# A change to a kernel

A Trainium2 kernel in raw Bass. Each change is traced through the code before it is run; then its result is given, and at the end why.

## The inputs

From the reference program:

~~~python
D_MODEL = 1024
BATCH = 1
SEQ = 512
DEPTH = 2
GRID_W = 64
CTX_LEN = 256
N_Q_HEADS = 8
N_KV_HEADS = 2
Q_PER_KV = N_Q_HEADS // N_KV_HEADS
HEAD_DIM = 64
WINDOW = 128
ATTN_BLOCK = WINDOW
ROPE_THETA = 10000.0
FNET_GROUPS = 4
FNET_GROUP_DIM = 128
ATTN_WIDTH = N_Q_HEADS * HEAD_DIM
KV_WIDTH = N_KV_HEADS * HEAD_DIM
FNET_WIDTH = FNET_GROUPS * FNET_GROUP_DIM
AB_IN_WIDTH = ATTN_WIDTH + 2 * KV_WIDTH + FNET_WIDTH
AB_OUT_WIDTH = ATTN_WIDTH + FNET_WIDTH
SGU_GROUPS = 8
SGU_GROUP_DIM = 128
SGU_WIDTH = SGU_GROUPS * SGU_GROUP_DIM
SGU_CHUNK = 128
PEER_HEADS = 8
PEER_NKEYS = 128
PEER_TOPK = 16
PEER_KEY_DIM = 256
PEER_EXPERTS = PEER_NKEYS * PEER_NKEYS
PEER_BLOCK = 128
N_MOD = 6
N_EVEN = (DEPTH + 1) // 2
N_ODD = DEPTH // 2
RMS_EPS = 1e-6
NEG_INF = -1e30
kernel_name = "hybrid_dit_swa_fnet_sgu_peer"
_drawn_inputs = setup_inputs
def setup_inputs(seed: int = 0) -> dict:
    key = jax.random.key(seed)
    ks = jax.random.split(key, 21)
    D = D_MODEL
    def nrm(k, shape, s):
        return jax.random.normal(k, shape, jnp.float32) * s
    return {
        "x": nrm(ks[0], (BATCH, SEQ, D), 1.0),
        "c": nrm(ks[1], (BATCH, D), 1.0),
        "ctx": nrm(ks[2], (BATCH, CTX_LEN, D), 1.0),
        "c_ctx": nrm(ks[3], (D,), 1.0),
        "ada_w": nrm(ks[4], (DEPTH, D, N_MOD * D), 0.3 * D ** -0.5),
        "ada_b": nrm(ks[5], (DEPTH, N_MOD * D), 0.02),
        "norm_mix_w": 1.0 + nrm(ks[6], (DEPTH, D), 0.02),
        "norm_ffn_w": 1.0 + nrm(ks[7], (DEPTH, D), 0.02),
        "ab_w_in": nrm(ks[8], (N_EVEN, D, AB_IN_WIDTH), D ** -0.5),
        "ab_w_out": nrm(ks[9], (N_EVEN, AB_OUT_WIDTH, D), AB_OUT_WIDTH ** -0.5),
        "attn_sink": nrm(ks[10], (N_EVEN, N_Q_HEADS), 0.5),
        "gs_w_in": nrm(ks[11], (N_ODD, D, 2 * SGU_WIDTH), D ** -0.5),
        "gs_norm_w": 1.0 + nrm(ks[12], (N_ODD, SGU_WIDTH), 0.02),
        "gs_w_s": nrm(ks[13], (N_ODD, SGU_GROUPS, SGU_CHUNK, SGU_CHUNK), SGU_CHUNK ** -0.5),
        "gs_b_s": 1.0 + nrm(ks[14], (N_ODD, SGU_GROUPS, SGU_CHUNK), 0.1),
        "gs_w_out": nrm(ks[15], (N_ODD, SGU_WIDTH, D), SGU_WIDTH ** -0.5),
        "peer_w_q": nrm(ks[16], (DEPTH, D, PEER_HEADS * PEER_KEY_DIM), D ** -0.5),
        "peer_keys": nrm(ks[17], (DEPTH, PEER_HEADS, 2, PEER_NKEYS, PEER_KEY_DIM // 2), (PEER_KEY_DIM // 2) ** -0.5),
        "peer_u": nrm(ks[18], (DEPTH, PEER_EXPERTS, D), D ** -0.5),
        "peer_v": nrm(ks[19], (DEPTH, PEER_EXPERTS, D), 1.0),
        "norm_out_w": 1.0 + nrm(ks[20], (D,), 0.02),
    }
def setup_inputs(seed=0):
    import zlib
    import numpy as np
    out = dict(_drawn_inputs(seed))
    spreads = {}
    factors = {'ctx': 3.51,
     'c_ctx': 2.764,
     'norm_mix_w': 5.601,
     'attn_sink': 8.0,
     'gs_norm_w': 8.0,
     'gs_b_s': 3.606,
     'norm_out_w': 2.95}
    for name, (base, spread) in spreads.items():
        noise = np.random.default_rng([zlib.crc32(name.encode()), seed]).standard_normal(out[name].shape)
        drawn = base * np.exp(spread * noise) if base else spread * noise
        out[name] = __import__('jax').numpy.asarray(drawn.astype(out[name].dtype))
    for name, factor in factors.items():
        out[name] = (out[name] * factor).astype(out[name].dtype)
    return out
~~~

## The kernel

This version passes the check below. Parts that the changes do not touch are left out, as marked.

~~~python
from contextlib import ExitStack
import numpy as np
import concourse.bass as bass
from concourse import mybir
F32 = mybir.dt.float32
F32R = mybir.dt.float32r
BF16 = mybir.dt.bfloat16
U32 = mybir.dt.uint32
ALU = mybir.AluOpType
ACT = mybir.ActivationFunctionType
AX = mybir.AxisListType
P = 128
D = 1024
KD = D // P
SEQ = 512
NB = SEQ // P
CTX = 256
NCB = CTX // P
DEPTH = 2
N_MOD = 6
HEADS, KV_HEADS, HEAD_DIM = 8, 2, 64
Q_PER_KV = HEADS // KV_HEADS
SCALE = HEAD_DIM ** -0.5
GRID_W = 64
THETA = 10000.0
FG = 4
SGU_G = 8
PH, NKEYS, TOPK = 8, 128, 16
HS = 2 * PH
HK = PH * TOPK
TG = 8
FETCHED = 2
PICKED = FETCHED * P
DENSE = SEQ - PICKED
CANDS = 80
EPS = 1e-6
NEG = -1e30
KEYS = 3 * P + CTX
SH_M, SC_M, G_M, SH_F, SC_F, G_F = range(N_MOD)
ROW_C, ROW_CCTX, ROW_MIX, ROW_FFN, ROW_OUT, ROW_SGU = 0, 8, 16, 32, 48, 56
SMALL_ROWS = 64
ADA_ROWS = N_MOD * KD
class Lay:
    def __init__(self, nc, tag, at, size):
        self.nc, self.tag, self.at, self.end = nc, tag, at, at + size
    def sb(self, name, shape, dt=F32):
        size = mybir.dt.size(dt)
        for n in shape[1:]:
            size *= n
        got = self.nc.alloc_sbuf_tensor_at(f"{self.tag}_{name}", shape, dt, offset=self.at)
        self.at += -(-size // 32) * 32
        assert self.at <= self.end, (name, self.at, self.end)
        return got
class Room:
    def __init__(self, nc, tag):
        self.nc, self.tag, self.stack, self.sems = nc, tag, ExitStack(), []
    def __enter__(self):
        self.stack.__enter__()
        return self
    def __exit__(self, *a):
        said = self.stack.__exit__(*a)
        if self.sems:
            self.nc.clear_and_free_semaphores(self.sems)
            self.nc.all_engine_barrier()
        return said
    def sb(self, name, shape, dt=F32):
        return self.stack.enter_context(self.nc.sbuf_tensor(f"{self.tag}_{name}", shape, dt))
    def ps(self, name, shape, dt=F32):
        return self.stack.enter_context(self.nc.psum_tensor(f"{self.tag}_{name}", shape, dt))
    def sem(self, name):
        self.sems.append(self.nc.alloc_semaphore(f"{self.tag}_{name}"))
        return self.sems[-1]
    def block(self):
        return self.stack.enter_context(self.nc.Block())
def preload(r, sp, ring, w):
    s = r.sem("ahead")
    for j in range(2):
        sp.dma_start(ring[j][:, :, :], w[j]).then_inc(s, 16)
    sp.wait_ge(s, 32)
def f32(ap):
    return ap.bitcast(F32)
def three_passes(nc, out, w_hi, w_lo, x_hi, x_lo, first, last):
    nc.tensor.matmul(out, w_hi, x_hi, start=first, stop=False)
    nc.tensor.matmul(out, w_hi, x_lo, start=False, stop=False)
    return nc.tensor.matmul(out, w_lo, x_hi, start=False, stop=last)
def load_phase(nc, t, xT, small, ada, ident, also):
    with Room(nc, "ada") as r:
        Q = 4
        QK = KD // Q
        PAIR = P // 2
# ... lines 91 to 110 left out
        VECTORS = DEPTH * N_MOD
        def strip(v, j):
            return t["ada_tiles"][bass.ds(v, 1), :, j * QK:(j + 1) * QK, :].rearrange("o p k n -> (o p) k n")
        def walk(engine, body):
            body(0, 0)
            body(1, 1)
            with engine.Fori(1, VECTORS // 2) as it:
                for u in range(2):
                    body(it * 2 + u, u)
# ... lines 120 to 142 left out
            def columns(v):
                pe.wait_ge(s_flat, v + 3)
                pe.wait_ge(s_out, v + 1)
                for m in range(KD):
                    mm = nc.tensor.matmul(cols[:, 2 * m:2 * m + 2], flat[:, m * P:(m + 1) * P],
                                          ident[:, 0:P:PAIR], start=True, stop=True)
                mm.then_inc(s_cols, 1)
# ... lines 150 to 172 left out
            def split_hi(v, j):
                act.wait_ge(s_in[j], v * 16 + 16)
                act.wait_ge(s_mm, v * Q + (j + 1))
                act.activation(w_hi[j][:, :, :], raw[j][:, :, :], ACT.Copy).then_inc(s_hi, 1)
            def take(v, u):
                act.wait_ge(s_mm, v * Q + 2 * Q)
                act.wait_ge(s_cols, v + 1)
                act.activation(flat[:, 0:512], out[u][0][:, :], ACT.Copy)
                act.activation(flat[:, 512:D], out[u][1][:, :], ACT.Copy).then_inc(s_flat, 1)
            def vector(v, u):
                for j in range(Q - 1):
                    split_hi(v, j)
                if u == 1 or not isinstance(v, int):
                    take(v - 1, 1 - u)
                split_hi(v, Q - 1)
# ... lines 188 to 201 left out
            def split_lo(v, j):
                dve.wait_ge(s_hi, v * Q + (j + 1))
                nc.vector.tensor_tensor(w_lo[j][:, :, :], raw[j][:, :, :], f32(w_hi[j][:, :, :]),
                                        ALU.subtract).then_inc(s_lo, 1)
            def take(v):
                dve.wait_ge(s_cols, v + 2)
                at = bass.ds(v * KD, KD)
                got = cols[:, 0:2 * KD].rearrange("p (m c) -> p c m", c=2)
                nc.vector.tensor_tensor(ada[:, 0, at], got[:, 0, :], bias[:, at], ALU.add)
                nc.vector.tensor_tensor(ada[:, 1, at], got[:, 1, :], bias[:, at], ALU.add).then_inc(s_out, 1)
            def low_halves(v):
                for j in range(Q):
                    split_lo(v, j)
                    if j == 1 and not (isinstance(v, int) and v < 2):
                        take(v - 2)
# ... lines 217 to 219 left out
def norm_phase(nc, tag, src, n, weight, shift, scale, hi, lo, ones, eps, plain=None, ring=None, next_w=None, halves=None):
    with Room(nc, tag) as r:
# ... lines 222 to 224 left out
        S = 4
# ... lines 226 to 233 left out
            def _(sp):
                preload(r, sp, ring, next_w)
        @block.tensor
        def _(pe):
            for i in range(KD // 2):
                pe.wait_ge(s_pair, i + 1)
                mm = nc.tensor.matmul(total[:, 0:n], ones[:, :], square[:, 2 * i, :],
                                      start=(i == 0), stop=(i == KD // 2 - 1))
            mm.then_inc(s_sum, 1)
# ... lines 243 to 304 left out
def gemm_phase(nc, tag, ring, w, tiles, hi, lo, n, take_act=None, take_dve=None, also=()):
    with Room(nc, tag) as r:
# ... lines 307 to 328 left out
        def take(engine, body, q, j):
            t = q * 2 + j
            engine.wait_ge(s_mm, t + 3)
            body(t, out[j][:, 0:n]).then_inc(s_out, 1)
        def split_hi(q, j):
            nc.scalar.wait_ge(s_in[j], q * 16 + 16)
            nc.scalar.wait_ge(s_mm, q * 2 + j + 1)
            nc.scalar.activation(w_hi[j][:, :, :], raw[j][:, :, :], ACT.Copy).then_inc(s_hi, 1)
        def split_lo(q, j):
            nc.vector.wait_ge(s_hi, q * 2 + j + 1)
            nc.vector.tensor_tensor(w_lo[j][:, :, :], raw[j][:, :, :], f32(w_hi[j][:, :, :]),
                                    ALU.subtract).then_inc(s_lo, 1)
        def walk(engine, split, body):
            if body:
# ... lines 343 to 357 left out
        def _(act):
            walk(act, split_hi, take_act)
        @block.vector
        def _(dve):
            walk(dve, split_lo, take_dve)
        @block.tensor
        def _(pe):
            pe.sem_inc(s_mm, 2)
            with pe.Fori(0, tiles // 2) as it:
                for j in range(2):
                    t = it * 2 + j
                    pe.wait_ge(s_lo, t + 1)
                    pe.wait_ge(s_out, t + 1)
                    for k in range(KD):
                        mm = three_passes(nc, out[j][:, 0:n], w_hi[j][:, k, :], w_lo[j][:, k, :],
                                          hi[:, k, :], lo[:, k, :], k == 0, k == KD - 1)
                    mm.then_inc(s_mm, 1)
def residual(nc, xT, gate):
    def take(t, ps):
        x = xT[:, bass.ds(t, 1), :].rearrange("p o n -> p (o n)")
        return nc.vector.scalar_tensor_tensor(out=x, in0=ps, scalar=gate[:, bass.ds(t, 1)], in1=x,
                                              op0=ALU.mult, op1=ALU.add)
    return take
def rope_phase(nc, qkT, swap, cos, sin):
    with Room(nc, "rope") as r:
# ... lines 383 to 387 left out
        def _(pe):
            for m in range(5):
                if m >= 2:
                    pe.wait_ge(s_sin, m - 1)
                nc.tensor.matmul(ps[m % 2][:, :], swap[:, :], qkT[:, m, 0:SEQ], start=True, stop=True).then_inc(s_mm, 1)
        @block.vector
        def _(dve):
            for m in range(5):
                dve.wait_ge(s_mm, m + 1)
                if m >= 2:
                    dve.wait_ge(s_add, m - 1)
                nc.vector.tensor_tensor(turned[m % 2][:, :], ps[m % 2][:, :], sin[:, :], ALU.mult).then_inc(s_sin, 1)
                nc.vector.tensor_tensor(qkT[:, m, 0:SEQ], qkT[:, m, 0:SEQ], cos[:, :], ALU.mult).then_inc(s_cos, 1)
                dve.wait_ge(s_sin, m + 1)
                dve.wait_ge(s_cos, m + 1)
                nc.vector.tensor_tensor(qkT[:, m, 0:SEQ], qkT[:, m, 0:SEQ], turned[m % 2][:, :],
                                        ALU.add).then_inc(s_add, 1)
def attention_phase(nc, t, qkT, kcT, vT, vcT, ident, hi, lo, tables):
    with Room(nc, "attn") as r:
# ... lines 407 to 414 left out
        ps_t = r.ps("ps_t", [P, 2, 512])
# ... lines 416 to 421 left out
        def spans(n):
            return [(b, {n - 1: 0, n: None, n + 1: 1}[b]) for b in (n - 1, n, n + 1) if 0 <= b < NB]
        @block.sync
        def _(sp):
            sp.dma_start(mask[:, :, :], t["band_mask"]).then_inc(q["in"], 16)
            sp.dma_start(sink[:, :], t["attn_sink"].partition_broadcast(P)).then_inc(q["in"], 16)
            chan, seq_c, seq_s = tables
            sp.dma_start(chan[:, :], t["dft_chan"]).then_inc(q["dft"], 16)
            sp.dma_start(seq_c[:, :, :], t["dft_cos"]).then_inc(q["dft"], 16)
            sp.dma_start(seq_s[:, :, :], t["dft_msin"]).then_inc(q["dft"], 16)
            sp.wait_ge(q["dft"], 48)
        @block.tensor
        def _(pe):
# ... lines 435 to 438 left out
            def scores(u):
                n, g, j = units[u]
                if u >= 2:
                    pe.wait_ge(q["sc"], u - 1)
                    pe.wait_ge(q["ctx"], u - 1)
                h = slice(g * 64, g * 64 + 64)
                lhs = qkT[h, j, n * P:(n + 1) * P]
                first, width = spans(n)[0][0], len(spans(n)) * P
                nc.tensor.matmul(ps_s[u % 2][:, 0, 0:width], lhs, qkT[h, 4, first * P:first * P + width],
                                 start=True, stop=True)
                nc.tensor.matmul(ps_s[u % 2][:, 1, 0:CTX], lhs, kcT[h, :], start=True, stop=True).then_inc(q["s"], 1)
            def turn(u):
                n, g, j = units[u]
                pe.wait_ge(q["norm"], u + 1)
                if u == 0:
                    pe.wait_ge(q["v"], 1)
                else:
                    pe.wait_ge(q["pt"], u)
                blocks = len(spans(n)) + NCB
                for b in range(blocks):
                    mm = nc.tensor.transpose(ps_t[:, b // 4, (b % 4) * P:(b % 4 + 1) * P],
                                             prob[u % 2][:, b * P:(b + 1) * P], ident[:, :])
                mm.then_inc(q["tr"], 1)
            def values(u):
                n, g, _ = units[u]
                pe.wait_ge(q["pt"], u + 1)
                w = u // Q_PER_KV
                if w >= 1:
                    pe.wait_ge(q["olo"], w)
                blocks = [b for b, _ in spans(n)] + [NB + c for c in range(NCB)]
                for i, b in enumerate(blocks):
                    mm = nc.tensor.matmul(ps_o[g * 64:g * 64 + 64, :], v[:, b, g * 64:g * 64 + 64],
                                          pT[w % 2][:, i, :, :].rearrange("p j n -> p (j n)"),
                                          start=(i == 0), stop=(i == len(blocks) - 1))
                mm.then_inc(q["pv"], 1)
# ... lines 474 to 482 left out
        def evacuate(act, u):
            n, g, j = units[u]
            w = u // Q_PER_KV
            act.wait_ge(q["tr"], u + 1)
            if j == 0 and w >= 2:
                act.wait_ge(q["pv"], w - 1)
            blocks = len(spans(n)) + NCB
            for b0, b1 in ((0, 4), (4, blocks)):
                if b1 > b0:
                    last = act.activation(pT[w % 2][:, b0:b1, j, :],
                                          ps_t[:, b0 // 4, 0:(b1 - b0) * P].rearrange("p (b n) -> p b n", n=P), ACT.Copy)
            last.then_inc(q["pt"], 1)
        def high_half(act, w):
            n, g, _ = units[w * Q_PER_KV]
            act.wait_ge(q["pv"], w + 1)
            hs = slice(g * 64, g * 64 + 64)
            act.activation(hi[hs, 0:Q_PER_KV, n * P:(n + 1) * P],
                           ps_o[hs, :].rearrange("p (j n) -> p j n", n=P), ACT.Copy).then_inc(q["ohi"], 1)
        @block.scalar
        def _(act):
            def context(u):
                c = len(spans(units[u][0])) * P
                act.wait_ge(q["s"], u + 1)
                if u >= 2:
                    act.wait_ge(q["exp"], 2 * (u - 1))
                act.activation(s_sb[u % 2][:, c:c + CTX], ps_s[u % 2][:, 1, 0:CTX], ACT.Copy).then_inc(q["ctx"], 1)
            def exponentials(u):
                n, g, j = units[u]
                c = len(spans(n)) * P
                act.wait_ge(q["nm"], u + 1)
                if u >= 2:
                    act.wait_ge(q["tr"], u - 1)
                st = stat[:, u % 2, :]
                h = g * Q_PER_KV + j
                act.activation(prob[u % 2][:, 0:c + CTX], s_sb[u % 2][:, 0:c + CTX], ACT.Exp, bias=st[:, 1:2],
                               scale=SCALE, accum_out=st[:, 2:3]).then_inc(q["exp"], 1)
                act.activation(st[:, 3:4], sink[:, h:h + 1], ACT.Exp, bias=st[:, 1:2]).then_inc(q["exp"], 1)
            context(0)
# ... lines 521 to 531 left out
        def _(dve):
            dve.wait_ge(q["vt"], 1)
            nc.vector.tensor_copy(v[:, 0:4, :], ps_t[:, 0, :].rearrange("p (b n) -> p b n", n=P))
            nc.vector.tensor_copy(v[:, 4:6, :], ps_t[:, 1, 0:2 * P].rearrange("p (b n) -> p b n", n=P)).then_inc(q["v"], 1)
            dve.wait_ge(q["in"], 32)
            done = [0]
            def low_half(w):
                n, g, _ = units[w * Q_PER_KV]
                dve.wait_ge(q["ohi"], w + 1)
                hs = slice(g * 64, g * 64 + 64)
                nc.vector.tensor_tensor(lo[hs, 0:Q_PER_KV, n * P:(n + 1) * P],
                                        ps_o[hs, :].rearrange("p (j n) -> p j n", n=P),
                                        f32(hi[hs, 0:Q_PER_KV, n * P:(n + 1) * P]), ALU.subtract).then_inc(q["olo"], 1)
            def front(u):
                n, g, j = units[u]
# ... lines 547 to 552 left out
                for i, (b, side) in enumerate(spans(n)):
# ... lines 554 to 556 left out
                    else:
                        last = nc.vector.tensor_tensor(s_sb[u % 2][:, part], ps_s[u % 2][:, 0, part], mask[:, side, :],
                                                       ALU.add)
                    last.then_inc(q["mx"], 1)
                    done[0] += 1
                dve.wait_ge(q["mx"], done[0])
# ... lines 563 to 571 left out
            def back(u):
                n, g, j = units[u]
                st = stat[:, u % 2, :]
                c = len(spans(n)) * P
                dve.wait_ge(q["exp"], 2 * (u + 1))
                nc.vector.tensor_tensor(st[:, 5:6], st[:, 2:3], st[:, 3:4], ALU.add).then_inc(q["den"], 1)
                dve.wait_ge(q["den"], u + 1)
                nc.vector.reciprocal(st[:, 6:7], st[:, 5:6]).then_inc(q["rec"], 1)
                dve.wait_ge(q["rec"], u + 1)
                nc.vector.tensor_scalar(prob[u % 2][:, 0:c + CTX], prob[u % 2][:, 0:c + CTX], st[:, 6:7], None,
                                        ALU.mult).then_inc(q["norm"], 1)
# ... lines 583 to 590 left out
def fourier_phase(nc, t, fT, tables, hi, lo, ring):
    with Room(nc, "fft") as r:
# ... lines 593 to 599 left out
        def _(sp):
            preload(r, sp, ring, t["w_ab_out"])
        @block.tensor
        def _(pe):
            def first(g):
                if g >= 2:
                    pe.wait_ge(s_mid, g - 1)
                for b in range(NB):
                    mm = nc.tensor.matmul(ps_a[g % 2][:, b // 2, (b % 2) * 256:(b % 2 + 1) * 256],
                                          fT[:, g, b * P:(b + 1) * P], chan[:, :], start=True, stop=True)
                mm.then_inc(s_a, 1)
# ... lines 611 to 623 left out
        def _(act):
            for g in range(FG):
                act.wait_ge(s_y, g + 1)
                act.activation(hi[:, 4 + g, :], ps_y[g % 2][:, :], ACT.Copy).then_inc(s_hi, 1)
        @block.vector
        def _(dve):
            def low(g):
                dve.wait_ge(s_hi, g + 1)
                nc.vector.tensor_tensor(lo[:, 4 + g, :], ps_y[g % 2][:, :], f32(hi[:, 4 + g, :]),
                                        ALU.subtract).then_inc(s_lo, 1)
            for g in range(FG):
                dve.wait_ge(s_a, g + 1)
# ... lines 636 to 642 left out
def sgu_phase(nc, t, zT, small, ident, eps, hi, lo, ring):
    with Room(nc, "sgu") as r:
# ... lines 645 to 651 left out
        ps_t = [r.ps(f"ps_t{j}", [P, 2, 512]) for j in range(2)]
# ... lines 653 to 657 left out
        def _(sp):
            sp.dma_start(ws[:, :, :], t["sgu_wT"]).then_inc(q["in"], 16)
            sp.dma_start(bs[:, :], t["gs_b_s"].partition_broadcast(P)).then_inc(q["in"], 16)
            preload(r, sp, ring, t["w_gs_out"])
# ... lines 662 to 680 left out
        def _(act):
            for b in range(NB):
                act.wait_ge(q["v"], b + 1)
                if b >= 1:
                    act.wait_ge(q["sq"], b)
                act.activation(square[:, :], v[b][:, :], ACT.Square, accum_out=stat[:, b, 0:1]).then_inc(q["sq"], 1)
                act.wait_ge(q["sq"], b + 1)
                act.activation(stat[:, b, 1:2], stat[:, b, 0:1], ACT.Sqrt, bias=eps[:, 0:1],
                               scale=1.0 / D).then_inc(q["std"], 1)
            for g in range(SGU_G):
                act.wait_ge(q["pr"], g + 1)
                act.activation(hi[:, g, :], prod[g % 2][:, :], ACT.Copy).then_inc(q["hi"], 1)
        @block.vector
        def _(dve):
            def scale_rows(b):
                dve.wait_ge(q["std"], b + 1)
                nc.vector.reciprocal(stat[:, b, 2:3], stat[:, b, 1:2]).then_inc(q["rs"], 1)
                dve.wait_ge(q["rs"], b + 1)
                nc.vector.tensor_scalar(v[b][:, :], v[b][:, :], stat[:, b, 2:3], None, ALU.mult).then_inc(q["vn"], 1)
            for b in range(NB):
                dve.wait_ge(q["t"], b + 1)
                nc.vector.tensor_copy(v[b][:, :], ps_t[b % 2][:, :, :].rearrange("p a n -> p (a n)")).then_inc(q["v"], 1)
                if b >= 1:
                    scale_rows(b - 1)
            scale_rows(NB - 1)
            dve.wait_ge(q["in"], 32)
            def low(g):
                dve.wait_ge(q["hi"], g + 1)
                nc.vector.tensor_tensor(lo[:, g, :], prod[g % 2][:, :], f32(hi[:, g, :]), ALU.subtract).then_inc(q["lo"], 1)
            for g in range(SGU_G):
                dve.wait_ge(q["m"], g + 1)
# ... lines 712 to 723 left out
                if g >= 1:
                    low(g - 1)
            low(SGU_G - 1)
class Experts:
    def __init__(self, nc, room, l, split_at):
        half = NKEYS * P * 4
        at = -(-nc.sbuf_base // 32) * 32
        self.gates = room.sb("gates", [P, 2, NKEYS, P])
        self.eidx = room.sb("eidx", [P, FETCHED, HK], U32)
        self.prob = room.sb("prob", [P, FETCHED, HK])
        self.dots = room.sb("dots", [P, FETCHED, HK])
        self.index = room.sb("index", [P, 2, P], BF16)
        self.share = room.sb("share", [P, 3, P])
        asks = Lay(nc, f"ask{l}", at, half)
        self.w_hi = [asks.sb(f"w_hi{j}", [P, KD, P], F32R) for j in range(3)]
        self.w_lo = [asks.sb(f"w_lo{j}", [P, KD, P], F32R) for j in range(3)]
        self.third = asks.sb("third", [P, KD, P])
        self.qT = [asks.sb(f"qT{j}", [P, SEQ]) for j in range(3)]
        self.keys = asks.sb("keys", [P, HS, NKEYS])
        self.kept = asks.sb("kept", [P, NB, NKEYS])
        self.idx = asks.sb("idx", [P, NB, TOPK], U32)
        self.back = nc.alloc_sbuf_tensor_at(f"back{l}", [P, KD, SEQ], F32, offset=at)
        self.first_late = 82
        begin = half + self.first_late * P * 4
        tops = Lay(nc, f"top{l}", at + begin, 2 * half - begin)
        self.val = tops.sb("val", [P, NB, HS, TOPK])
        self.idx2 = tops.sb("idx2", [P, NB, 2, PH, TOPK, 2], BF16)
        self.cand = tops.sb("cand", [P, PH, CANDS])
        self.best = tops.sb("best", [P, PH, TOPK])
        self.pos = tops.sb("pos", [P, PH, TOPK], U32)
        self.pos_i = tops.sb("pos_i", [P, 2, HK], U32)
        self.pos_f = tops.sb("pos_f", [P, 2, HK])
        self.parts = tops.sb("parts", [P, 4, HK])
        self.place = tops.sb("place", [P, 2, HK], BF16)
        self.less = tops.sb("less", [P, 2, PH, TOPK])
        self.den = tops.sb("den", [P, 2, PH])
        self.pack = tops.sb("pack", [P, NB - FETCHED, 3, HK])
        self.pair = tops.sb("pair", [P, 2, HK])
        self.piece = tops.sb("piece", [P, 2, P], BF16)
        self.iota_ak = tops.sb("iota_ak", [P, TOPK, TOPK], BF16)
        spare = Lay(nc, f"spare{l}", split_at, 2 * KD * SEQ * 4)
        self.far = [nc.alloc_sbuf_tensor_at(f"far{l}_{j}", [P, D], F32, offset=split_at + j * D * 4) for j in range(4)]
        self.hot = [spare.sb(f"hot{j}", [P, 4, TG // 2, NKEYS, 2], BF16) for j in range(2)]
        self.acts = [spare.sb(f"acts{j}", [P, 2, 2, P]) for j in range(4)]
        self.ring = spare.sb("ring", [P, KD, P])
        self.pick = spare.sb("pick", [P, PH, TOPK, TOPK], BF16)
def query_phase(nc, t, l, xT, x_dram, hi, lo, ring, hs, ident, q):
    with Room(nc, f"ask{l}") as r:
        raw = [ring[0], ring[1], q.third]
        R = len(raw)
        TOPS = 5 * NB + 1
        out = [r.ps(f"out{j}", [P, 512]) for j in range(2)]
        turned = r.ps("turned", [P, FETCHED, D])
        ps = [r.ps(f"scores{j}", [P, NB, NKEYS]) for j in range(2)]
        s_in = [r.sem(f"in{j}") for j in range(R)]
# ... lines 779 to 804 left out
            def ask(m):
                pe.wait_ge(s_lo, m + 1)
                if m >= 2:
                    pe.wait_ge(s_q, m - 1)
                for k in range(KD):
                    mm = three_passes(nc, out[m % 2][:, :], q.w_hi[m % R][:, k, :], q.w_lo[m % R][:, k, :],
                                      hi[:, k, :], lo[:, k, :], k == 0, k == KD - 1)
                mm.then_inc(s_mm, 1)
            def score(m):
                if m == 0:
                    pe.wait_ge(s_keys, 16)
                pe.wait_ge(s_q, m + 1)
                if m >= 2:
                    pe.wait_ge(s_top, TOPS * (m - 2) + 3 * NB)
                for b in range(NB):
                    mm = nc.tensor.matmul(ps[m % 2][:, b, :], q.qT[m % 3][:, b * P:(b + 1) * P], q.keys[:, m, :],
                                          start=True, stop=True)
                mm.then_inc(s_score, 1)
# ... lines 823 to 828 left out
        def _(act):
            def split_hi(m):
                act.wait_ge(s_in[m % R], 16 * (m // R + 1))
                if m >= R:
                    act.wait_ge(s_mm, m - R + 1)
                act.activation(q.w_hi[m % R][:, :, :], raw[m % R][:, :, :], ACT.Copy).then_inc(s_hi, 1)
            split_hi(0)
            split_hi(1)
# ... lines 837 to 842 left out
            for m in range(HS):
                act.wait_ge(s_mm, m + 1)
                if m >= 3:
                    act.wait_ge(s_score, m - 2)
                act.activation(q.qT[m % 3][:, :], out[m % 2][:, :], ACT.Copy).then_inc(s_q, 1)
                if m + R < HS:
                    split_hi(m + R)
        @block.vector
        def _(dve):
            n = [0]
            def mark(ins):
                n[0] += 1
                ins.then_inc(s_top, 1)
            def split_lo(m):
                dve.wait_ge(s_hi, m + 1)
                nc.vector.tensor_tensor(q.w_lo[m % R][:, :, :], raw[m % R][:, :, :], f32(q.w_hi[m % R][:, :, :]),
                                        ALU.subtract).then_inc(s_lo, 1)
            def top16(m):
                low, high = slice(0, 8), slice(8, 16)
# ... lines 862 to 886 left out
def experts_phase(nc, t, l, xT, x_dram, ring, hs, hd, ident, iota, gate, q):
    with Room(nc, f"exp{l}") as r:
        DB = NB - FETCHED
        GROUPS = P // TG
        SLOTS = 2 * FETCHED * HK
        HALF = FETCHED * HK
        STEPS = 23
        ORDER = [0, 2, 3, 1]
        PAIRS = NKEYS // 2
        NEAR = 248
        GATES_AFTER = {13 + 9 * g // 5: g for g in range(GROUPS)}
        GATES_AFTER.update({41 + 7 * g // 5: GROUPS + g for g in range(GROUPS)})
        DONE_AFTER = {g: 2 * p + 2 for p, g in GATES_AFTER.items()}
        WEIGH_AFTER = {p - 1: g for p, g in GATES_AFTER.items()}
        EXP_AFTER = {2: 0, 5: 2, 21: 3, 35: 1}
        TURN_AFTER = {9: 2, 28: 3}
        ROUTE_AT = {n: (2, n) for n in range(STEPS)}
        ROUTE_AT.update({32 + 21 * n // 10: (3, n) for n in range(STEPS)})
        ROUTE_AT.update({82 + 18 * n // 10: (1, n) for n in range(STEPS)})
        SOFTMAX_AT = {5: 0, 23: 2, 80: 3, 123: 1}
        COLUMNS_AT = {28: 2, 124: 3}
        HOTS_AT = {30 + 6 * g: g for g in range(GROUPS)}
        HOTS_AT.update({126 + 6 * g: GROUPS + g for g in range(GROUPS)})
        SPREAD_AT = {39 + 6 * g: g for g in range(GROUPS)}
        SPREAD_AT.update({135 + 6 * g: GROUPS + g for g in range(GROUPS)})
        POST = [p for p in range(PAIRS) if p > min(GATES_AFTER)]
        POST_AT = {41 + 342 * (p - 14) // 100 if p <= 40 else 130 + 4 * (p - 40): p for p in POST}
        def known(p):
            n = P // TG * DB * TG
            for after, g in GATES_AFTER.items():
                if after >= p:
                    n = min(n, g * TG)
            return min(n, P), max(n - P, 0)
        raw = [ring[0], ring[1], q.ring]
        R = len(raw)
        rows = [xT[:, 2 * j:2 * j + 2, :].rearrange("p k n -> p (k n)") for j in range(4)]
        rows += [x[:, :] for x in q.far]
        def row_of(n):
            return n % 4 if n < NEAR else n % 8
        def turn_of(n):
            return n // 4 if n < NEAR else (n - NEAR) // 8 + (NEAR // 4 if n % 8 < 4 else 0)
# ... lines 928 to 932 left out
        ps_t = r.ps("ps_t", [P, 2, 512])
        ps_g = [dn[:, 4 * j:4 * j + 4, :].rearrange("p m n -> p (m n)").rearrange("p (k n) -> p k n", k=TG)
                for j in range(2)]
# ... lines 936 to 938 left out
        s_mm, s_act, s_gmm, s_gev, s_turn, s_accT = (
            r.sem(x) for x in ("multiplied", "activated", "gates_multiplied", "gates_taken", "turned", "sums_turned"))
        s_routed = r.sem("routed")
        s_share = r.sem("shares_known")
        s_d, s_less, s_exp, s_pack, s_one, s_hot, s_eidx, s_used, s_gelu, s_wt, s_spread, s_post, s_res = (
            r.sem(x) for x in ("chain", "less", "exp", "packed", "onehot", "hot", "experts_known", "row_used",
                               "dots_activated", "row_weights", "gates_spread", "acts_spread", "residual_added"))
        block = r.block()
        @block.sync
        def _(sp):
# ... lines 949 to 951 left out
            for c in range(2, 2 * NKEYS):
# ... lines 953 to 956 left out
                else:
                    sp.dma_start(raw[c % R][:, :, :].rearrange("p k n -> p (k n)"),
                                 v_dram[l * NKEYS + c - NKEYS]).then_inc(s_in[c % R], 16)
            sp.dma_start(q.back[:, :, :], x_dram).then_inc(s_back, 16)
            sp.wait_ge(s_back, 16)
        @block.gpsimd
        def _(pool):
            for n in range(SLOTS):
# ... lines 965 to 970 left out
                elif n >= NEAR + 4:
                    pool.wait_ge(s_gmm, DB * GROUPS)
                elif n >= 4:
                    pool.wait_ge(s_used, n - 3)
# ... lines 975 to 979 left out
        def _(pe):
            def up(c):
                pe.wait_ge(s_in[c % R], 16 * (c // R + 1))
                if c >= 2:
                    pe.wait_ge(s_act, c - 1)
                for k in range(KD):
                    mm = nc.tensor.matmul(outs[:, c % 2, 0:DENSE], raw[c % R][:, k, :], hd[:, k, :],
                                          start=(k == 0), stop=(k == KD - 1))
                mm.then_inc(s_mm, 1)
            def turn(b):
                pe.wait_ge(s_pack, b - FETCHED + 1)
                for i in range(3):
                    mm = nc.tensor.transpose(ps_t[:, 0, i * P:(i + 1) * P], q.pack[:, b - FETCHED, i, :], ident[:, :])
                mm.then_inc(s_turn, 1)
            def gates_of(g):
                pe.wait_ge(s_hot, g + 1)
                if g >= 2:
                    pe.wait_ge(s_gev, g - 1)
                    pe.wait_ge(s_spread, g - 1)
                hot = q.hot[g % 2]
                for k in range(TG):
                    for p in range(3):
                        mm = nc.tensor.matmul(ps_g[g % 2][:, k, :], hot[:, 3, k // 2, :, k % 2],
                                              hot[:, p, k // 2, :, k % 2], start=(p == 0), stop=(p == 2))
                mm.then_inc(s_gmm, 1)
            def down(c):
                at = NKEYS + c
                pe.wait_ge(s_in[at % R], 16 * (at // R + 1))
                for m in range(KD):
                    mm = nc.tensor.matmul(dn[:, m, :], raw[at % R][:, m, :], gates[:, :, c, :],
                                          start=(c == 0 and m % 2 == 0), stop=(c == NKEYS - 1), skip_group_check=True)
                mm.then_inc(s_mm, 1)
            for c in range(NKEYS):
                up(c)
                if c % 2 == 1 and c // 2 in TURN_AFTER:
                    turn(TURN_AFTER[c // 2])
                if c % 2 == 1 and c // 2 in GATES_AFTER:
                    gates_of(GATES_AFTER[c // 2])
            pe.wait_ge(s_gev, DB * GROUPS)
            pe.wait_ge(s_spread, DB * GROUPS)
            pe.wait_ge(s_post, len(POST))
            for c in range(NKEYS):
                down(c)
            pe.wait_ge(s_act, NKEYS)
            for b in range(FETCHED):
                pe.wait_ge(s_used, HALF + (b + 1) * HK)
# ... lines 1026 to 1030 left out
        def _(act):
            def gelu(c):
# ... lines 1033 to 1036 left out
                if p in POST and c % 2 == 0 and p - 4 in POST:
                    act.wait_ge(s_post, POST.index(p - 4) + 1)
                if c == q.first_late:
                    act.wait_ge(s_routed, 1)
                from_ = outs[:, c % 2, 0:DENSE].rearrange("p (b n) -> p b n", b=DB)
                if post == (0, 0):
                    last = act.activation(gates[:, :, c, :], from_, ACT.Gelu_apprx_tanh)
                elif post == (P, P):
                    last = act.activation(held[:, :, c % 2, :], from_, ACT.Gelu_apprx_tanh)
                else:
                    for b, n in enumerate(post):
                        if n > 0:
                            last = act.activation(held[:, b, c % 2, 0:n], from_[:, b, 0:n], ACT.Gelu_apprx_tanh)
                        if n < P:
                            last = act.activation(gates[:, b, c, n:P], from_[:, b, n:P], ACT.Gelu_apprx_tanh)
                last.then_inc(s_act, 1)
            def weigh(g):
                hot = q.hot[g % 2]
                act.wait_ge(s_share, g // GROUPS + 1)
                act.wait_ge(s_one, g + 1)
                for k in range(TG):
                    at = g % GROUPS * TG + k
                    for p in (2, 1, 0):
                        last = act.activation(hot[:, p, k // 2, :, k % 2], hot[:, 0, k // 2, :, k % 2], ACT.Copy,
                                              scale=q.share[:, p, at:at + 1])
                last.then_inc(s_hot, 1)
            def take_gates(g):
                act.wait_ge(s_gmm, g + 1)
                b, k, c = g // GROUPS, g % GROUPS, DONE_AFTER[g]
                if c < NKEYS:
                    act.activation(gates[:, b, c:NKEYS, k * TG:(k + 1) * TG],
                                   ps_g[g % 2][:, :, c:NKEYS].rearrange("p k n -> p n k"), ACT.Copy).then_inc(s_gev, 1)
                else:
                    act.sem_inc(s_gev, 1)
            for c in range(NKEYS):
                gelu(c)
                if c % 2 == 1 and c // 2 in EXP_AFTER:
                    b = EXP_AFTER[c // 2]
                    slot_of = q.less[:, ORDER.index(b) % 2, :, :]
                    act.wait_ge(s_less, ORDER.index(b) + 1)
                    act.activation(slot_of, slot_of, ACT.Exp).then_inc(s_exp, 1)
                if c % 2 == 1 and c // 2 in GATES_AFTER:
                    take_gates(GATES_AFTER[c // 2])
                if c % 2 == 1 and c // 2 in WEIGH_AFTER:
                    weigh(WEIGH_AFTER[c // 2])
            for b in range(FETCHED):
                act.wait_ge(s_used, (b + 1) * HK)
                act.activation(q.dots[:, b, :], q.dots[:, b, :], ACT.Gelu_apprx_tanh).then_inc(s_gelu, 1)
        @block.vector
        def _(dve):
            n = [0]
            def mark(ins):
                n[0] += 1
                ins.then_inc(s_d, 1)
            def settled():
                if n[0]:
                    dve.wait_ge(s_d, n[0])
            grid = [P, PH, TOPK, TOPK]
            def route(b, step):
# ... lines 1096 to 1111 left out
                elif step in (2, 5):
# ... lines 1113 to 1115 left out
                    if step == 5:
                        nc.vector.tensor_tensor(q.less[:, ORDER.index(b) % 2, :, :], q.best[:, :, :],
                                                q.best[:, :, 0:1].broadcast_to([P, PH, TOPK]),
                                                ALU.subtract).then_inc(s_less, 1)
                elif step == 3:
                    for h in range(PH):
# ... lines 1122 to 1167 left out
            def softmax(b):
                dve.wait_ge(s_exp, ORDER.index(b) + 1)
                less = q.less[:, ORDER.index(b) % 2, :, :]
                mark(nc.vector.reduce_sum(q.den[:, 0, :], less, AX.X))
                settled()
                mark(nc.vector.reciprocal(q.den[:, 1, :], q.den[:, 0, :]))
                settled()
                to = q.prob[:, b, :] if b < FETCHED else q.pack[:, b - FETCHED, 2, :]
                last = nc.vector.tensor_tensor(to.rearrange("p (h k) -> p h k", k=TOPK), less,
                                               q.den[:, 1, :].unsqueeze(2).broadcast_to([P, PH, TOPK]), ALU.mult)
                if b < FETCHED:
                    mark(last)
                else:
                    last.then_inc(s_pack, 1)
            def columns(b):
                if b > FETCHED:
                    dve.wait_ge(s_hot, (b - FETCHED) * GROUPS)
                dve.wait_ge(s_turn, b - FETCHED + 1)
                mark(nc.vector.tensor_copy(q.index[:, :, :], ps_t[:, 0, 0:2 * P].rearrange("p (c n) -> p c n", n=P)))
                mark(nc.vector.tensor_copy(q.share[:, 0, :], ps_t[:, 0, 2 * P:3 * P]))
                for p in range(2):
                    settled()
                    mark(nc.vector.tensor_copy(q.piece[:, p, :], q.share[:, p, :]))
                    settled()
                    last = nc.vector.tensor_tensor(q.share[:, p + 1, :], q.share[:, p, :], q.piece[:, p, :],
                                                   ALU.subtract)
                    if p == 0:
                        mark(last)
                last.then_inc(s_share, 1)
            def one_hots(g):
                hot = q.hot[g % 2]
                if g >= 2:
                    dve.wait_ge(s_gmm, g - 1)
                settled()
                at = slice(g % GROUPS * TG, g % GROUPS * TG + TG)
                shape = [P, TG // 2, NKEYS, 2]
                keys_of = iota[:, :, :].unsqueeze(1).broadcast_to(shape)
                def pairs(row):
                    return row.rearrange("p (q k) -> p q k", k=2).unsqueeze(2).broadcast_to(shape)
                nc.vector.tensor_tensor(hot[:, 0, :, :, :], keys_of, pairs(q.index[:, 0, at]), ALU.is_equal)
                nc.vector.tensor_tensor(hot[:, 3, :, :, :], keys_of, pairs(q.index[:, 1, at]),
                                        ALU.is_equal).then_inc(s_one, 1)
            def spread(g):
                b, k, c = g // GROUPS, g % GROUPS, DONE_AFTER[g]
                dve.wait_ge(s_gev, g + 1)
                dve.wait_ge(s_act, c)
                cut = gates[:, b, 0:c, k * TG:(k + 1) * TG]
                nc.vector.tensor_tensor(cut, cut, ps_g[g % 2][:, :, 0:c].rearrange("p k n -> p n k"),
                                        ALU.mult).then_inc(s_spread, 1)
            def post(p):
                dve.wait_ge(s_act, 2 * p + 2)
                dve.wait_ge(s_gev, sum(after < p for after in GATES_AFTER))
                held, (n0, n1), pair = q.acts[p % 4], known(p), slice(2 * p, 2 * p + 2)
# ... lines 1221 to 1223 left out
                else:
                    cut = gates[:, 0, pair, 0:n0]
                    last = nc.vector.tensor_tensor(cut, cut, held[:, 0, :, 0:n0], ALU.mult)
                    if n1 > 0:
                        cut = gates[:, 1, pair, 0:n1]
                        last = nc.vector.tensor_tensor(cut, cut, held[:, 1, :, 0:n1], ALU.mult)
                last.then_inc(s_post, 1)
            def slot(i):
                b, k = (i % HALF) // HK, i % HK
# ... lines 1233 to 1270 left out
            dve.wait_ge(s_back, 16)
            dve.wait_ge(s_mm, 2 * NKEYS)
            for m in range(KD):
                nc.vector.scalar_tensor_tensor(out=xT[:, m, PICKED:SEQ], in0=dn[:, m, :], scalar=gate[:, m:m + 1],
# ... lines 1275 to 1284 left out
def program(nc, t, out):
    x_dram = nc.dram_tensor("stream", (P, KD, SEQ), F32, kind="Internal").ap()
    with Room(nc, "all") as r:
# ... lines 1288 to 1294 left out
        ones = r.sb("ones", [P, P])
# ... lines 1296 to 1298 left out
        def mod(l, which, cond=0):
            at = (l * N_MOD + which) * KD
            return ada[:, cond, at:at + KD]
        with Room(nc, "mix0") as m0:
            kvcT = m0.sb("kvcT", [P, 2, CTX])
            with Room(nc, "ctx") as cr:
# ... lines 1305 to 1307 left out
                with Room(nc, "const") as c:
# ... lines 1309 to 1311 left out
                    def _(dve):
                        nc.vector.memset(ones[:, :], 1.0).then_inc(s_m, 1)
                        nc.vector.memset(eps[:, :], EPS).then_inc(s_m, 1)
                        dve.wait_ge(s_m, 2)
# ... lines 1316 to 1364 left out
            def _(sp):
                sp.dma_start(out, y[:, :, :]).then_inc(s_o, 16)
                sp.wait_ge(s_o, 16)
def tiles_of(w):
    k, n = w.shape
    return w.reshape(k // P, P, n // P, P).transpose(2, 1, 0, 3)
def channels_first(x):
    return x.reshape(x.shape[0], KD, P).transpose(2, 1, 0)
def constants():
    half = HEAD_DIM // 2
# ... lines 1375 to 1388 left out
    def dft(n):
        a = 2 * np.pi * (np.outer(np.arange(n), np.arange(n)) % n) / n
        return np.cos(a) / np.sqrt(n), np.sin(a) / np.sqrt(n)
# ... lines 1392 to 1402 left out
def kernel(**inputs):
# ... lines 1404 to 1432 left out
    t = {k: nc.dram_tensor(f"in_{k}", v.shape, mybir.dt.from_np(v.dtype), kind="ExternalInput").ap()
         for k, v in arrays.items()}
    out = nc.dram_tensor("out_T", (P, KD, SEQ), F32, kind="ExternalOutput").ap()
# ... lines 1436 to 1440 left out
~~~

## The check

Each version is built for the chip and then run in the instruction-level simulator with its race detector on. The run must end, and the outputs must be finite and agree with the reference within bounds. A version can fail by a data race, a semaphore race, a deadlock, NaN or inf, wrong values, a read of memory that it has not written, or a refusal by the build. The simulator fills memory that was never written with NaN and refuses most reads of bytes that still belong to an earlier tile.

## Change 1, to the kernel above

~~~diff
--- before.py
+++ after.py
@@ -733,7 +733,7 @@
         self.prob = room.sb("prob", [P, FETCHED, HK])
         self.dots = room.sb("dots", [P, FETCHED, HK])
         self.index = room.sb("index", [P, 2, P], BF16)
-        self.share = room.sb("share", [P, 3, P])
+        self.share = room.sb("share", [P, P])
         asks = Lay(nc, f"ask{l}", at, half)
         self.w_hi = [asks.sb(f"w_hi{j}", [P, KD, P], F32R) for j in range(3)]
         self.w_lo = [asks.sb(f"w_lo{j}", [P, KD, P], F32R) for j in range(3)]
@@ -759,11 +759,15 @@
         self.den = tops.sb("den", [P, 2, PH])
         self.pack = tops.sb("pack", [P, NB - FETCHED, 3, HK])
         self.pair = tops.sb("pair", [P, 2, HK])
-        self.piece = tops.sb("piece", [P, 2, P], BF16)
         self.iota_ak = tops.sb("iota_ak", [P, TOPK, TOPK], BF16)
         spare = Lay(nc, f"spare{l}", split_at, 2 * KD * SEQ * 4)
         self.far = [nc.alloc_sbuf_tensor_at(f"far{l}_{j}", [P, D], F32, offset=split_at + j * D * 4) for j in range(4)]
-        self.hot = [spare.sb(f"hot{j}", [P, 4, TG // 2, NKEYS, 2], BF16) for j in range(2)]
+        pairs, at = [P, 2, TG // 2, NKEYS, 2], spare.at
+        self.hot = [spare.sb(f"hot{j}", pairs) for j in range(2)]
+        bytes_of = TG * NKEYS * 4
+        self.ones_of = [[nc.alloc_sbuf_tensor_at(f"ones{l}_{j}{side}", pairs[:1] + pairs[2:], BF16,
+                                                 offset=at + (2 * j + side) * bytes_of + bytes_of // 2)
+                         for side in range(2)] for j in range(2)]
         self.acts = [spare.sb(f"acts{j}", [P, 2, 2, P]) for j in range(4)]
         self.ring = spare.sb("ring", [P, KD, P])
         self.pick = spare.sb("pick", [P, PH, TOPK, TOPK], BF16)
@@ -998,9 +1002,8 @@
                     pe.wait_ge(s_spread, g - 1)
                 hot = q.hot[g % 2]
                 for k in range(TG):
-                    for p in range(3):
-                        mm = nc.tensor.matmul(ps_g[g % 2][:, k, :], hot[:, 3, k // 2, :, k % 2],
-                                              hot[:, p, k // 2, :, k % 2], start=(p == 0), stop=(p == 2))
+                    mm = nc.tensor.matmul(ps_g[g % 2][:, k, :], hot[:, 1, k // 2, :, k % 2], hot[:, 0, k // 2, :, k % 2],
+                                          start=True, stop=True)
                 mm.then_inc(s_gmm, 1)
             def down(c):
                 at = NKEYS + c
@@ -1050,16 +1053,19 @@
                         if n < P:
                             last = act.activation(gates[:, b, c, n:P], from_[:, b, n:P], ACT.Gelu_apprx_tanh)
                 last.then_inc(s_act, 1)
-            def weigh(g):
-                hot = q.hot[g % 2]
-                act.wait_ge(s_share, g // GROUPS + 1)
-                act.wait_ge(s_one, g + 1)
-                for k in range(TG):
+            def weigh(g, half):
+                hot, ones_of = q.hot[g % 2], q.ones_of[g % 2]
+                if half == 0:
+                    act.wait_ge(s_share, g // GROUPS + 1)
+                    act.wait_ge(s_one, g + 1)
+                for k in range(half * TG // 2, (half + 1) * TG // 2):
                     at = g % GROUPS * TG + k
-                    for p in (2, 1, 0):
-                        last = act.activation(hot[:, p, k // 2, :, k % 2], hot[:, 0, k // 2, :, k % 2], ACT.Copy,
-                                              scale=q.share[:, p, at:at + 1])
-                last.then_inc(s_hot, 1)
+                    last = act.activation(hot[:, 0, k // 2, :, k % 2], ones_of[0][:, k // 2, :, k % 2], ACT.Copy,
+                                          scale=q.share[:, at:at + 1])
+                if half == 1:
+                    last = act.activation(hot[:, 1, :, :, :].rearrange("p q n k -> p (q n k)"),
+                                          ones_of[1][:, :, :, :].rearrange("p q n k -> p (q n k)"), ACT.Copy)
+                    last.then_inc(s_hot, 1)
             def take_gates(g):
                 act.wait_ge(s_gmm, g + 1)
                 b, k, c = g // GROUPS, g % GROUPS, DONE_AFTER[g]
@@ -1077,8 +1083,8 @@
                     act.activation(slot_of, slot_of, ACT.Exp).then_inc(s_exp, 1)
                 if c % 2 == 1 and c // 2 in GATES_AFTER:
                     take_gates(GATES_AFTER[c // 2])
-                if c % 2 == 1 and c // 2 in WEIGH_AFTER:
-                    weigh(WEIGH_AFTER[c // 2])
+                if c // 2 in WEIGH_AFTER:
+                    weigh(WEIGH_AFTER[c // 2], c % 2)
             for b in range(FETCHED):
                 act.wait_ge(s_used, (b + 1) * HK)
                 act.activation(q.dots[:, b, :], q.dots[:, b, :], ACT.Gelu_apprx_tanh).then_inc(s_gelu, 1)
@@ -1184,18 +1190,9 @@
                     dve.wait_ge(s_hot, (b - FETCHED) * GROUPS)
                 dve.wait_ge(s_turn, b - FETCHED + 1)
                 mark(nc.vector.tensor_copy(q.index[:, :, :], ps_t[:, 0, 0:2 * P].rearrange("p (c n) -> p c n", n=P)))
-                mark(nc.vector.tensor_copy(q.share[:, 0, :], ps_t[:, 0, 2 * P:3 * P]))
-                for p in range(2):
-                    settled()
-                    mark(nc.vector.tensor_copy(q.piece[:, p, :], q.share[:, p, :]))
-                    settled()
-                    last = nc.vector.tensor_tensor(q.share[:, p + 1, :], q.share[:, p, :], q.piece[:, p, :],
-                                                   ALU.subtract)
-                    if p == 0:
-                        mark(last)
-                last.then_inc(s_share, 1)
+                nc.vector.tensor_copy(q.share[:, :], ps_t[:, 0, 2 * P:3 * P]).then_inc(s_share, 1)
             def one_hots(g):
-                hot = q.hot[g % 2]
+                ones_of = q.ones_of[g % 2]
                 if g >= 2:
                     dve.wait_ge(s_gmm, g - 1)
                 settled()
@@ -1204,8 +1201,8 @@
                 keys_of = iota[:, :, :].unsqueeze(1).broadcast_to(shape)
                 def pairs(row):
                     return row.rearrange("p (q k) -> p q k", k=2).unsqueeze(2).broadcast_to(shape)
-                nc.vector.tensor_tensor(hot[:, 0, :, :, :], keys_of, pairs(q.index[:, 0, at]), ALU.is_equal)
-                nc.vector.tensor_tensor(hot[:, 3, :, :, :], keys_of, pairs(q.index[:, 1, at]),
+                nc.vector.tensor_tensor(ones_of[0][:, :, :, :], keys_of, pairs(q.index[:, 0, at]), ALU.is_equal)
+                nc.vector.tensor_tensor(ones_of[1][:, :, :, :], keys_of, pairs(q.index[:, 1, at]),
                                         ALU.is_equal).then_inc(s_one, 1)
             def spread(g):
                 b, k, c = g // GROUPS, g % GROUPS, DONE_AFTER[g]
~~~

### Trace

1. Hunks in order.
 - `self.share` shrinks from `[P, 3, P]` to `[P, P]`.
 - `piece` goes. `hot` becomes fp32 `[P, 2, 4, 128, 2]`. `ones_of[j][side]` are new bf16 names laid over part of `hot[j]`.
 - `gates_of`: one fp32 matmul per k replaces three bf16 ones, into the same `ps_g[g % 2]`.
 - `weigh(g, half)`: four k per half from `ones_of[0]` to `hot[:, 0]`, then one flat copy of side 1 and the `s_hot` increment.
 - The ACT loop calls `weigh` after both chunks of a pair.
 - `columns`: one share copy, which increments `s_share`.
 - `one_hots` writes `ones_of` in place of `hot`; `s_one` stays.

2. Space. The old `hot[j]` held 4·4·128·2 bf16 = 8192 bytes per partition. The new one holds 2·4·128·2 fp32 = 8192 bytes, so `acts`, `ring` and `pick` keep their offsets. `far` is four rows of 4096 bytes over the same 16384 bytes, and `pool.wait_ge(s_gmm, DB * GROUPS)` still precedes its reuse. Nothing grows.

3. Offsets of the alias. `bytes_of` = 8·128·4 = 4096. Relative to its side, fp32 element i of `hot` occupies bytes 4i to 4i+3. Bf16 element j of `ones_of` occupies 2048+2j and 2049+2j. Thus fp32 element i covers ones 2i−1024 and 2i−1023 once i ≥ 512. Both use the index (k//2)·256 + 2n + k%2.

4. Is the flat copy of side 1 safe in place? Writing i destroys ones up to 2i−1023, which is at most i for i ≤ 1023. The flat order is ascending, so each source element is read no later than the write that destroys it. At i = 512 ones 0 and 1 die; at i = 1023 ones 1022 and 1023 die. No later instruction of that group reads them. In ascending order this copy destroys nothing that it still needs.

5. Is side 0 safe, where the order is by k rather than flat?
 - k = 0 to 3 write i from 0 to 511, bytes below 2048, so no ones are touched.
 - k = 4 writes even i from 512 to 766 and destroys ones 0 to 509 in part; all belong to k = 0 to 3, already read.
 - k = 5 writes odd i from 513 to 767 and destroys ones 2 to 511, likewise spent.
 - k = 6 writes even i from 768 to 1022. At i = 896 it writes bytes 3584 to 3587. Ones 768 and 769 lie there.
 - k = 7 reads odd ones 769, 771, up to 1023. Ones 769 lies at bytes 3586 and 3587.
 So k = 7 reads bytes that k = 6 has written. The same holds for ones 769+4m with m from 0 to 63: every even n of k = 7.

6. What orders those two ACT instructions? Within `weigh(g, 1)` the loop issues k = 4, 5, 6, 7 with no increment on k = 6 and no `act.wait_ge` before k = 7; `s_share` and `s_one` are waited on only at half 0. They are neighbours on one queue. The Trainium skill's VectorE page states that a same-engine read-after-write without a semaphore can be stale, and mentions a ScalarE accumulator output used as the next operand among the stale cases. The code itself treats ACT this way: between the Square and the Sqrt of `sgu_phase` stands `act.wait_ge(q["sq"], b + 1)`. The k = 6 write against the k = 7 read is therefore an unordered access pair. The old loop read `hot[:, 0]` of its own k and wrote that slice last, so it had no such read-after-write.

7. If the order does hold, what does k = 7 get? The high half of fp32 element 896+2m, the k = 6 product at n = 64+m, replaces the one-hot at n = 2m. An even first index of the eighth token loses its weight, and products of its neighbour can enter. One token in eight of the dense half is wrong. This is a value fault behind the same lines, in every group from g = 0 on.

8. Who writes `ones_of` before reuse? `one_hots(g)` waits for `s_gmm` ≥ g−1, so group g−2's matmuls are complete, and these waited on `s_hot`, which is carried by the last ACT instruction of that group. Cross-engine reuse of the slot is ordered. The side 0 products complete before the later flat copy on ACT's strict FIFO as the PSUM page describes queues; the skill does not spell out completion of earlier ScalarE writes, and this adds nothing to step 6.

9. Matmul operands. Both are fp32, K = 128, N = 128, with 8-byte steps in SBUF. Output is `[P, 128]` fp32; eight k fill 4096 bytes, as before. `start=True` with `stop=True` needs no accumulation across k, and zero-region clearing of neighbours drops only bits. Legal.

10. `columns`. Index is marked in `s_d` and `one_hots` calls `settled()`. The share copy raises `s_share` to 1 and then 2, and `weigh` waits for g // GROUPS + 1. For b = 3, `s_hot` ≥ 16 protects the old share. No waiter on the removed marks remains, as `n[0]` counts emitted ones.

11. Does the earlier `weigh(g, 0)` close a wait cycle? For g = 0, p = 13, it follows gelu(24), and `HOTS_AT` slot 30 precedes `POST_AT` slot 41: no cycle. For g = 23: `GATES_AFTER` gives p = 41 + 49//5 = 50, so `WEIGH_AFTER` is 49 and half 0 follows gelu(98), with `s_act` at 99. It needs `s_one` ≥ 24, from `one_hots(23)` at slot 126+42 = 168. `post(49)` has slot 130+36 = 166 and begins with `dve.wait_ge(s_act, 100)`, which needs gelu(99), behind `weigh(23, 0)`. If the slots run in ascending order on the DVE, this is a cycle. The old call stood after gelu(99), with `s_act` at 100. The DVE driving loop is left out, so the order is only suggested by the tables.

12. Ranking. The unordered pair of step 6 occurs already in `weigh(0, 1)` after gelu(25) of the first layer, long before chunk 98. The cycle of step 11 comes later, and the wrong weights of step 7 would be seen only in a finished run. The forecast is a data race on the overlapped bytes of `hot[:, 0]` and `ones_of[0]` between k = 6 and k = 7, with a hang as the next likely outcome.

Verdict before the run: it fails with a data race (chance of passing: 3 in 100).

### Result

The version read memory that it had not written, or went out of bounds.

~~~text
RuntimeError: Attempt to read data for sbuf tensor ones0_00_3278 (id: 145) accessed memory that's potentially conflicting with
  - spare0_hot0_3276 (line 50, 
~~~

## Trying a fix

Steps 5 to 7 found it: `ones0_00` is `ones_of[0]`, and `spare0_hot0` holds the overwritten bytes; the cut message names no element. Writing each k contiguously keeps the overlay. Step 11's likely cycle needs `weigh` half 0 after the odd chunk.

~~~diff
--- before.py
+++ after.py
@@ -1003,5 +1003,7 @@
                 hot = q.hot[g % 2]
                 for k in range(TG):
-                    mm = nc.tensor.matmul(ps_g[g % 2][:, k, :], hot[:, 1, k // 2, :, k % 2], hot[:, 0, k // 2, :, k % 2],
+                    row = hot[:, 0, k // 2, :, :].rearrange("p n k -> p (n k)")
+                    row = row[:, k % 2 * NKEYS:(k % 2 + 1) * NKEYS]
+                    mm = nc.tensor.matmul(ps_g[g % 2][:, k, :], hot[:, 1, k // 2, :, k % 2], row,
                                           start=True, stop=True)
                 mm.then_inc(s_gmm, 1)
@@ -1061,5 +1063,7 @@
                 for k in range(half * TG // 2, (half + 1) * TG // 2):
                     at = g % GROUPS * TG + k
-                    last = act.activation(hot[:, 0, k // 2, :, k % 2], ones_of[0][:, k // 2, :, k % 2], ACT.Copy,
+                    row = hot[:, 0, k // 2, :, :].rearrange("p n k -> p (n k)")
+                    row = row[:, k % 2 * NKEYS:(k % 2 + 1) * NKEYS]
+                    last = act.activation(row, ones_of[0][:, k // 2, :, k % 2], ACT.Copy,
                                           scale=q.share[:, at:at + 1])
                 if half == 1:
@@ -1084,6 +1088,6 @@
                 if c % 2 == 1 and c // 2 in GATES_AFTER:
                     take_gates(GATES_AFTER[c // 2])
-                if c // 2 in WEIGH_AFTER:
-                    weigh(WEIGH_AFTER[c // 2], c % 2)
+                if (c - 1) // 2 in WEIGH_AFTER:
+                    weigh(WEIGH_AFTER[(c - 1) // 2], (c - 1) % 2)
             for b in range(FETCHED):
                 act.wait_ge(s_used, (b + 1) * HK)
~~~

Now k = 6 overwrites only ones 512 to 767, already spent, and k = 7 writes ones 768+2n and 769+2n as it reads 769+2n. The matmul reads the same contiguous row. Half 0 returns to its old wait point; half 1, without waits, follows the next even chunk, before `take_gates`. The remaining risk is the overlapping in-place copy, if the simulator treats it differently from ascending order. Chance of passing: 82 in 100.

The patched version failed with a data race.

~~~text
RaceCondition: Single-core race (core 0)
WRITE(spare0_hot0_3276) without proper synchronization with prior op READ(ones0_00_3278) which is Activation instruction #419, but this WRITE is only synchronized with Activation instructions through #417.
Prior Instruction I-10006 : ACT Activation wait:S[exp0_onehot]>=1 out=[dt.float32@spare0_hot0_3276_set:[[2048, 128], [1, 128]]] in=[dt.bfloat16@ones0_00_3278_set:[[1024, 128], [2, 128]], 0, dt.float32@peer0_share_set:[[128, 128], [1, 1]], 0] func=ActivationFunctionType.Copy 
Current Instruction I-10012 : ACT Activation out=[dt.float32@spare0_hot0_3276_set+512:[[2048, 128], [1, 128]]] in=[dt.bfloat16@ones0_00_3278_set+512:[[1024, 128], [2, 128]], 0, dt.float32@peer0_share_set+4:[[128, 128], [1, 1]], 0] func=ActivationFunctionType.Copy 
~~~

### A second try, on top of the first

The run shows that the first patch fell short: the refused read no longer appears, but queue order alone was taken to protect bytes already read. Instruction #419 is k = 0 of `weigh(0, 0)`; it reads `ones0_00` elements 0, 2, up to 254. The write at `spare0_hot0` +512 is k = 4, covering ones 0 to 255, and is synchronized only through #417. Nothing in `weigh` makes a later product wait for earlier ones to finish reading. The same slip holds for k = 5 over pair 1, k = 6 over pair 2, and k = 7 over the ones of k = 6. A repair needs a completion count on every product and a wait before each k from 4 on. The flat copy of side 1 overlaps no earlier instruction's read.

~~~diff
--- before.py
+++ after.py
@@ -945,4 +945,5 @@
         s_routed = r.sem("routed")
         s_share = r.sem("shares_known")
+        s_scaled = r.sem("rows_scaled")
         s_d, s_less, s_exp, s_pack, s_one, s_hot, s_eidx, s_used, s_gelu, s_wt, s_spread, s_post, s_res = (
             r.sem(x) for x in ("chain", "less", "exp", "packed", "onehot", "hot", "experts_known", "row_used",
@@ -1063,8 +1064,10 @@
                 for k in range(half * TG // 2, (half + 1) * TG // 2):
                     at = g % GROUPS * TG + k
+                    if half == 1:
+                        act.wait_ge(s_scaled, g * TG + k)
                     row = hot[:, 0, k // 2, :, :].rearrange("p n k -> p (n k)")
                     row = row[:, k % 2 * NKEYS:(k % 2 + 1) * NKEYS]
                     last = act.activation(row, ones_of[0][:, k // 2, :, k % 2], ACT.Copy,
-                                          scale=q.share[:, at:at + 1])
+                          scale=q.share[:, at:at + 1]).then_inc(s_scaled, 1)
                 if half == 1:
                     last = act.activation(hot[:, 1, :, :, :].rearrange("p q n k -> p (q n k)"),
~~~

Before k = 4 to 7 the count g * TG + k covers every earlier product, so each overwritten one has been read. All increments and waits lie on ACT in order, so no cycle or uncounted race arises; the count ends at 256 per layer. The remaining risks are one more semaphore in the room, and the self-overlap inside k = 7 and the flat copy, which no wait can order. Chance of passing: 82 in 100.

The patched version passed the check.

The passed run confirms the contiguous row plus `s_scaled`; nothing ran on a chip. The patch cures both faults under the check; k = 4 and 5 wait for more than needed. Moving `weigh` guesses at the left-out DVE loop; no run tested it alone. "overlaps no earlier instruction's read" is false: `gates_of(g - 2)` read `hot[:, 1]`, ordered through `s_gmm`. "on every product" exceeds the need: k = 7 needs no count. So does "a wait before each k from 4 on": k = 4's wait for k = 0 to 3 already covers what k = 5 overwrites.

## Why change 1 failed

The check's rule decides the first fault: most reads of bytes that hold another tile's data are refused. k = 7 is the likely reader, since k = 0 to 6 read no byte already overwritten.

The race detector decides the second: an overwrite under another name and pattern than an earlier read, as here, must be ordered after the completion of that read, and here it did not accept ACT queue order.

Before the change, each k read its one-hots in `hot[:, 0]` and wrote the same slice last, under the same name and at the same addresses. The other products lay in slices of their own, so no k touched another's one-hots.

By the code, the first fault would harm a chip too (not run): taken in order, k = 7 reads parts of k = 6's products in place of one-hots. Without order the result depends on timing. No run shows that a chip would meet the second fault; `s_scaled` gives the race detector the order that it asks for.

The trace in hindsight. Step 5 found the right bytes, but its "already read" counted issue as completion; the first try repeated that with "already spent", and its run refuted it. Steps 7 and 12 drew the wrong class from the bytes. Step 6 rightly saw that no wait stands between k = 6 and k = 7, but step 12 took a race on that pair as the first failure, and step 7 had the ordered case as "a value fault". The stated check already says that the simulator "refuses most reads of bytes that still belong to an earlier tile". Two names over one range, with a write under `hot0` before a read of the same bytes under `ones0_00`, meet that rule even with a wait between them. A race was there as well, on an earlier pair: the k = 4 write against the k = 0 read.

Step 11's cycle is still unshown by a run, and the driving loop is left out. The patched version puts half 0 back after the odd chunk, where `post(49)` already finds `s_act` at 100, so it does not have that cycle.

To carry over. When a change lays two tensor names over the same bytes and converts one into the other in place, follow the bytes in the order of the actual loop, here strided by k, and not in flat order. If a later read under the old name meets bytes last written under the new one, the simulator's refusal comes for most reads, whether or not the two are ordered. Where a later write, under another name and pattern as here, meets bytes that an earlier instruction read, check that something waits for that read to complete; being issued first is not enough for the race detector here.
